# A change to a kernel

A Trainium2 kernel in Tile. Each change is traced through the code before it is run; then its result is given, and at the end why.

## The inputs

From the reference program:

~~~python
D_MODEL = 1024
BATCH = 1
SEQ = 512
DEPTH = 1
CHUNK = 64
N_MEM = 256
EPS = 1e-6
NEG_INF = -1e30
N_NORMS = 6
BRANCH_DIM = D_MODEL // 2
N_BRANCH = 3
HEAD_DIM = 64
A_Q_HEADS = BRANCH_DIM // HEAD_DIM
A_KV_HEADS = 2
A_GROUP = A_Q_HEADS // A_KV_HEADS
A_Q_DIM = A_Q_HEADS * HEAD_DIM
A_KV_DIM = A_KV_HEADS * HEAD_DIM
WINDOW = 128
WINDOW_CHUNKS = WINDOW // CHUNK
ATT_BLOCK = 128
SGU_CHUNK = 128
SGU_GROUPS = 4
SGU_DIM = BRANCH_DIM
SGU_GROUP_DIM = SGU_DIM // SGU_GROUPS
POOL_WINDOWS = (2, 4, 8, 16)
POOL_GROUPS = 4
POOL_DIM = BRANCH_DIM
POOL_GROUP_DIM = POOL_DIM // POOL_GROUPS
IN_SIZES = (A_Q_DIM, A_KV_DIM, A_KV_DIM, SGU_DIM, SGU_DIM, POOL_DIM, N_BRANCH * D_MODEL)
IN_DIM = A_Q_DIM + 2 * A_KV_DIM + 2 * SGU_DIM + POOL_DIM + N_BRANCH * D_MODEL
MEM_HEADS = 4
MEM_HEAD_DIM = 128
MEM_DIM = MEM_HEADS * MEM_HEAD_DIM
D_FF = 4 * D_MODEL
kernel_name = "hybrid_gated_parallel_streaming_trunk"
_drawn_inputs = setup_inputs
def setup_inputs(seed: int = 0) -> dict:
    key = jax.random.key(seed)
    ks = jax.random.split(key, 20)
    f32 = jnp.float32
    def dense(k, shape, fan_in):
        return jax.random.normal(k, shape, f32) * (fan_in ** -0.5)
    return {
        "x": jax.random.normal(ks[0], (BATCH, SEQ, D_MODEL), f32),
        "mem": jax.random.normal(ks[1], (BATCH, N_MEM, D_MODEL), f32),
        "g_norm": 1.0 + 0.1 * jax.random.normal(ks[2], (DEPTH, N_NORMS, D_MODEL), f32),
        "g_mem": 1.0 + 0.1 * jax.random.normal(ks[3], (DEPTH, D_MODEL), f32),
        "w_in": dense(ks[4], (DEPTH, D_MODEL, IN_DIM), D_MODEL),
        "attn_sinks": 0.5 * jax.random.normal(ks[5], (DEPTH, A_Q_HEADS), f32),
        "w_spatial": dense(ks[6], (DEPTH, SGU_GROUPS, SGU_CHUNK, SGU_CHUNK), SGU_CHUNK),
        "b_spatial": 1.0 + 0.1 * jax.random.normal(ks[7], (DEPTH, SGU_GROUPS, SGU_CHUNK), f32),
        "g_sgu": 1.0 + 0.1 * jax.random.normal(ks[8], (DEPTH, SGU_DIM), f32),
        "w_pool": dense(ks[9], (DEPTH, POOL_GROUPS, POOL_GROUP_DIM, POOL_GROUP_DIM), POOL_GROUP_DIM),
        "pool_scale": 1.0 + 0.1 * jax.random.normal(ks[10], (DEPTH, POOL_DIM), f32),
        "w_branch": dense(ks[11], (DEPTH, N_BRANCH, BRANCH_DIM, D_MODEL), BRANCH_DIM),
        "w_out": dense(ks[12], (DEPTH, D_MODEL, D_MODEL), D_MODEL),
        "w_q_mem": dense(ks[13], (DEPTH, D_MODEL, MEM_DIM), D_MODEL),
        "w_kv_mem": dense(ks[14], (DEPTH, D_MODEL, 2 * MEM_DIM), D_MODEL),
        "w_o_mem": dense(ks[15], (DEPTH, MEM_DIM, D_MODEL), MEM_DIM),
        "w_up": dense(ks[16], (DEPTH, D_MODEL, D_FF), D_MODEL),
        "w_down": dense(ks[17], (DEPTH, D_FF, D_MODEL), D_FF),
    }
def setup_inputs(seed=0):
    import zlib
    import numpy as np
    out = dict(_drawn_inputs(seed))
    spreads = {}
    factors = {'attn_sinks': 23.983}
    for name, (base, spread) in spreads.items():
        noise = np.random.default_rng([zlib.crc32(name.encode()), seed]).standard_normal(out[name].shape)
        drawn = base * np.exp(spread * noise) if base else spread * noise
        out[name] = __import__('jax').numpy.asarray(drawn.astype(out[name].dtype))
    for name, factor in factors.items():
        out[name] = (out[name] * factor).astype(out[name].dtype)
    return out
~~~

## The kernel

This version passes the check below.

~~~python
import math
from contextlib import ExitStack
import numpy as np
import concourse.bass as bass
import concourse.tile as tile
from concourse import mybir
from concourse._compat import with_exitstack
F32 = mybir.dt.float32
F32R = mybir.dt.float32r
AF = mybir.ActivationFunctionType
ALU = mybir.AluOpType
AX = mybir.AxisListType
P = 128
D = 1024
S = 512
NT = S // P
KD = D // P
HALF = 256
M = 256
EPS = 1e-6
NEG = -8e30
NSLOT, NHALF, NBIG = 45, 9, 8
WARM = 8
LAG = 2
FILL0 = 2
AHEAD = 4
NU0 = 2
UPK, UP0 = 4, 6
T_Q = 0
T_K = T_Q + 4
T_V = T_K + 1
T_SV = T_V + 1
T_SU = T_SV + 4
T_PC = T_SU + 4
T_GATE = T_PC + 4
T_BR = T_GATE + 24
T_OUT = T_BR + 12
T_QM = T_OUT + 8
T_KM = T_QM + 4
T_VM = T_KM + 4
T_OM = T_VM + 4
T_UP = T_OM + 4
T_DN = T_UP + 32
START = (T_K, T_V, T_Q)
N_W = T_DN + 32
C_ID, C_MA, C_M0, C_RC = 0, 128, 384, 640
C_N = 656
V_G, V_GM, V_PS = 0, 48, 56
V_N = 60
@with_exitstack
def trunk(ctx: ExitStack, tc: tile.TileContext, xT, memT, wst, cst, vec, rows, wsp, wpl, out):
    nc = tc.nc
    per = ctx.enter_context(tc.tile_pool(name="per", bufs=1))
    wp = ctx.enter_context(tc.tile_pool(name="wp", bufs=1))
    sl = ctx.enter_context(tc.tile_pool(name="sl", bufs=1))
    pp = ctx.enter_context(tc.tile_pool(name="pp", bufs=8, space=bass.MemoryType.PSUM))
    cs = per.tile([P, C_N], F32, name="cs")
    vc = per.tile([P, V_N], F32, name="vc")
    ident = cs[:, C_ID:C_ID + P]
    ones = per.tile([P, 1], F32, name="ones")
    mhalf = per.tile([P, 4], F32, name="mhalf")
    nc.vector.memset(ones, 1.0)
    nc.vector.memset(mhalf, -0.5)
    def slot(name, dt=F32, shape=None):
        return sl.tile(shape or [P, S], dt, name=name, tag="slot", bufs=NSLOT)
    def half(name):
        return sl.tile([P, HALF], F32, name=name, tag="half", bufs=NHALF)
    def tiny(name):
        return sl.tile([P, 4], F32, name=name, tag=name, bufs=3)
    def pair(name, shape=None):
        return slot(name + "h", F32R, shape), slot(name + "l", F32R, shape)
    def bank(name="ps"):
        return pp.tile([P, 512], F32, name=name, tag="ps")
    keep = tc.keep_in_program_order
    def mm(*args, **kw):
        keep(nc.tensor.matmul(*args, **kw))
    def turn(o, i):
        keep(nc.tensor.transpose(o, i, ident))
    wdma = {}
    def wtiles(i):
        return [wp.tile([P, 1024], dt, name=f"w{c}{i}", tag=f"w{c}", bufs=n)
                for c, dt, n in (("raw", F32, 2), ("hi", F32R, 8), ("lo", F32R, 8))]
    def wtile(i, fence=()):
        raw, hi, lo = wtiles(i)
        wdma[i] = nc.sync.dma_start(raw, wst[i]).ins
        with ExitStack() as c:
            for ins in fence:
                c.enter_context(tc.issue_after(ins))
            split(hi, lo, raw)
        return hi, lo
    def after(i, dst, src):
        with tc.issue_after(wdma[i]):
            nc.sync.dma_start(dst, src)
    def free(ins):
        return ins
    def split(hi, lo, src, order=free):
        return (order(nc.scalar.copy(hi, src)).ins,
                order(nc.vector.tensor_tensor(lo, src, hi.bitcast(F32), op=ALU.subtract)).ins)
    def split_scaled(hi, lo, src, g, order=free):
        order(nc.scalar.activation(hi, src, AF.Identity, scale=g))
        order(nc.vector.scalar_tensor_tensor(lo, src, g, hi.bitcast(F32), op0=ALU.mult, op1=ALU.subtract))
    def mm3(o, a, b, first, last):
        mm(o, lhsT=a[0], rhs=b[0], start=first, stop=False)
        mm(o, lhsT=a[0], rhs=b[1], start=False, stop=False)
        mm(o, lhsT=a[1], rhs=b[0], start=False, stop=last)
    def blk(w, j, n=P):
        return tuple(z[:, j * n:(j + 1) * n] for z in w)
    def cut(act, lo, hi):
        return tuple(z[:, lo:hi] for z in act)
    def halfcut(hf):
        return hf * HALF, (hf + 1) * HALF
    def gemm(w, act, j0, nk, ps, lo=0, hi=S):
        for k in range(nk):
            mm3(ps, blk(w, j0 + k), cut(act[k], lo, hi), k == 0, k == nk - 1)
    def sqacc(sacc, src, first, n, eng=None, order=free):
        if first:
            order(nc.scalar.activation(sacc, src, AF.Square))
        else:
            sq = half("sq") if n == HALF else slot("sq")
            order(nc.scalar.activation(sq, src, AF.Square))
            order((eng or nc.vector).tensor_tensor(sacc, sacc, sq, op=ALU.add))
    class Rstd:
        def __init__(self, sacc, n, dim=D):
            self.t = n // P
            ps = bank()
            for i in range(self.t):
                mm(ps[:, i:i + 1], lhsT=sacc[:, i * P:(i + 1) * P], rhs=ones, start=True, stop=True)
            ms, self.rs = tiny("ms"), sl.tile([P, 4], F32, name="rs", tag="rs", bufs=4)
            nc.vector.tensor_scalar(ms[:, :self.t], ps[:, :self.t], 1.0 / dim, EPS, op0=ALU.mult, op1=ALU.add)
            nc.gpsimd.tensor_tensor(self.rs[:, :self.t], ms[:, :self.t], mhalf[:, :self.t], op=ALU.pow)
        def spread(self):
            ps = bank()
            for i in range(self.t):
                mm(ps[:, i * P:(i + 1) * P], lhsT=self.rs[:, i:i + 1].broadcast_to([P, P]), rhs=ident,
                   start=True, stop=True)
            return ps[:, :self.t * P]
        def copied(self):
            n = self.t * P
            t = half("rb") if n == HALF else slot("rb")
            self.end = nc.vector.tensor_copy(t, self.spread()).ins
            return t
    mg = []
    with ExitStack() as c1:
        a = c1.enter_context(tc.tile_pool(name="a", bufs=1))
        warm, ps = slot("warm"), bank()
        nc.vector.memset(warm, 0.0)
        nc.scalar.activation(warm[:, P:2 * P], warm[:, :P], AF.Identity)
        for _ in range(WARM):
            mm(ps[:, :P], lhsT=warm[:, :P], rhs=warm[:, :P], start=True, stop=True)
        x0 = [slot(f"x0_{k}") for k in range(KD)]
        xg = [pair(f"xg{k}") for k in range(KD)]
        sink = a.tile([P, 8], F32, name="sink", tag="sink")
        nc.sync.dma_start(vc, vec)
        raw = {i: wtiles(START[i]) for i in range(3)}
        order = [("x", 0), ("w", 0, 0), ("w", 1, 0), ("x", 1), ("x", 2), ("x", 3), ("w", 0, 1), ("w", 1, 1), ("x", 4),
                 ("x", 5), ("x", 6), ("x", 7)]
        for o in order:
            if o[0] == "x":
                nc.sync.dma_start(x0[o[1]], xT[o[1] * P:(o[1] + 1) * P, :])
            else:
                c = slice(o[2] * 512, (o[2] + 1) * 512)
                nc.sync.dma_start(raw[o[1]][0][:, c], wst[START[o[1]], :, c])
        nc.sync.dma_start(raw[2][0], wst[START[2]])
        nc.sync.dma_start(cs, cst)
        nc.sync.dma_start(sink, rows[0:1, 0:8].broadcast_to([P, 8]))
        for o in order:
            if o[0] == "x":
                split_scaled(*xg[o[1]], x0[o[1]], vc[:, V_G + o[1]:V_G + o[1] + 1], keep)
            else:
                c = slice(o[2] * 512, (o[2] + 1) * 512)
                r, h, l = raw[o[1]]
                split(h[:, c], l[:, c], r[:, c], keep)
        sacc = slot("sacc")
        for k in range(KD):
            if k == 3:
                split(*raw[2][1:], raw[2][0], keep)
            sqacc(sacc, x0[k], k == 0, S, order=keep)
        def block(i, w=None, fence=()):
            ps = bank()
            gemm(w or wtile(i, fence), xg, 0, KD, ps)
            return ps
        def scaled(ps, name):
            t = slot(name)
            nc.vector.tensor_tensor(t, ps, rb0, op=ALU.mult)
            return t
        pk, pv = bank(), bank()
        for k in range(KD):
            for ps, w in ((pk, raw[0][1:]), (pv, raw[1][1:])):
                mm3(ps, blk(w, k), xg[k], k == 0, k == KD - 1)
        pq = [block(T_Q, raw[2][1:])]
        r0 = Rstd(sacc, S)
        pq.append(block(T_Q + 1))
        rb0 = r0.copied()
        vs = scaled(pv, "vs")
        kk = pair("k")
        split(*kk, scaled(pk, "ks"))
        vh, vl = pair("v", [P, NT, P])
        q = []
        for b in range(4):
            if b > 1:
                pq.append(block(T_Q + b))
            q.append(pair(f"q{b}"))
            qend = split(*q[b], scaled(pq[b], f"qs{b}"))
        def quad(name, dt=F32R):
            return a.tile([P, 4, S], dt, name=name, tag="y", bufs=4)
        yah, yal = quad("yah"), quad("yal")
        nsink = a.tile([P, 8], F32, name="nsink", tag="nsink")
        with tc.issue_after(r0.end):
            nc.vector.tensor_scalar_mul(nsink, sink, -1.0)
        units = [(n, h) for n in range(NT) for h in range(2)]
        prob, ptr, exps, ends, stats, maxed = {}, {}, [], {}, {}, {}
        def scores(i):
            n, h = units[i]
            r = slice(h * 64, (h + 1) * 64)
            ks = max(n - 1, 0) * P
            mo = C_MA if n else C_M0
            mask = cs[:, mo:mo + 256].unsqueeze(1).broadcast_to([P, 2, 256])
            prob[i] = [slot(f"s{i}{bp}", F32, [P, 2, 256]) for bp in range(2)]
            mx, ng, es, den, rd = (tiny(z) for z in ("mx", "ng", "es", "den", "rd"))
            for bp in range(2):
                ps = bank()
                for j in range(2):
                    b = 2 * bp + j
                    mm3(ps[:, j * 256:(j + 1) * 256], tuple(z[r, n * P:(n + 1) * P] for z in q[b]),
                        tuple(z[r, ks:ks + 256] for z in kk), True, True)
                nc.vector.tensor_tensor(prob[i][bp], ps.rearrange("p (j k) -> p j k", j=2), mask, op=ALU.add)
                nc.vector.tensor_reduce(mx[:, 2 * bp:2 * bp + 2], prob[i][bp], op=ALU.max, axis=AX.X)
            sk = sink[:, 4 * h:4 * h + 4]
            nc.vector.scalar_tensor_tensor(ng, mx, -0.125, nsink[:, 4 * h:4 * h + 4], op0=ALU.mult, op1=ALU.min)
            maxed[i] = nc.vector.tensor_tensor(es, sk, ng, op=ALU.add).ins
            for b in range(4):
                s = prob[i][b // 2][:, b % 2, :]
                nc.scalar.activation(s, s, AF.Exp, bias=ng[:, b:b + 1], scale=0.125, accum_out=den[:, b:b + 1])
            exps.append(nc.scalar.activation(es, es, AF.Exp).ins)
            stats[i] = es, den, rd
        def normalised(i):
            es, den, rd = stats[i]
            with tc.issue_after(maxed[min(i + 1, len(units) - 1)]):
                nc.vector.tensor_tensor(den, den, es, op=ALU.add)
                nc.vector.reciprocal(rd, den)
                for bp in range(2):
                    s = prob[i][bp]
                    nc.vector.tensor_tensor(s, s, rd[:, 2 * bp:2 * bp + 2].unsqueeze(2).broadcast_to([P, 2, 256]),
                                            op=ALU.mult)
        def turned(i):
            n, h = units[i]
            ptr[i] = []
            for kb in range(2 if n else 1):
                pt = bank()
                for b in range(4):
                    turn(pt[:, b * P:(b + 1) * P], prob[i][b // 2][:, b % 2, kb * P:(kb + 1) * P])
                ptr[i].append(pair(f"t{i}{kb}"))
                ends[i] = split(*ptr[i][kb], pt)
        def mixed(i):
            n, h = units[i]
            r = slice(h * 64, (h + 1) * 64)
            ks = max(n - 1, 0)
            po = bank()
            nb = len(ptr[i])
            for kb in range(nb):
                mm3(po, (vh[:, ks + kb, :], vl[:, ks + kb, :]), ptr[i][kb], kb == 0, kb == nb - 1)
            po4 = po[r].rearrange("p (b i) -> p b i", b=4)
            split(yah[r, :, n * P:(n + 1) * P], yal[r, :, n * P:(n + 1) * P], po4)
        def fence(j):
            i = j - FILL0 - AHEAD
            if i >= 0:
                return exps[min(i, len(exps) - 1)], maxed[min(i, len(exps) - 1)]
            return qend if j > 1 else (r0.end,)
        ssv = a.tile([P, NT], F32, name="ssv", tag="ssv")
        vn, wsv = [], []
        def vgate(t):
            if not wsv:
                wsv.extend(wtile(T_SV + i, fence(8 + NU0 + i)) for i in range(4))
            ps = bank()
            for k in range(KD):
                mm3(ps, cut(xg[k], t * P, (t + 1) * P), blk(wsv[k // 2], k % 2, 512), k == 0, k == KD - 1)
            vn.append(ps)
        def vgelu(t):
            gv = slot(f"gv{t}")
            nc.scalar.activation(gv, vn[t], AF.Gelu_apprx_tanh, scale=r0.rs[:, t:t + 1])
            nc.scalar.activation(slot("sq"), gv, AF.Square, accum_out=ssv[:, t:t + 1])
            vn[t] = gv
        u = {}
        def ugate(g):
            u[g] = scaled(block(T_SU + g, None, fence(8 + g)), f"u{g}")
        def ugelu(g):
            nc.scalar.activation(u[g], u[g], AF.Gelu_apprx_tanh)
        sg0 = [quad("sg0a", F32), quad("sg0b", F32)]
        def gate0(d):
            nc.vector.tensor_tensor(sg0[d // 4][:, d % 4, :], block(T_GATE + d, None, fence(d)), rb0, op=ALU.mult)
        fill = [lambda d=d: gate0(d) for d in range(KD)] + [lambda g=g: ugate(g) for g in range(NU0)] + [
            lambda t=t: vgate(t) for t in range(NT)]
        for i in range(len(units) + LAG):
            if i == 0:
                for _ in range(FILL0):
                    fill.pop(0)()
            if i < len(units):
                scores(i)
            if 1 <= i <= len(units):
                normalised(i - 1)
            if i >= LAG:
                turned(i - LAG)
            fill.pop(0)()
            if i == 0:
                pt = bank()
                for n in range(NT):
                    turn(pt[:, n * P:(n + 1) * P], vs[:, n * P:(n + 1) * P])
                split(vh, vl, pt.rearrange("p (n c) -> p n c", n=NT))
            if i >= LAG:
                mixed(i - LAG)
        while fill:
            fill.pop(0)()
        with tc.issue_after(exps[-1]):
            for t in range(NT):
                vgelu(t)
            for g in range(NU0):
                ugelu(g)
        with tc.issue_after(ends[len(units) - 1][0]):
            for i in range(2):
                nc.scalar.activation(sg0[i], sg0[i], AF.Sigmoid)
        bsp, gsg = slot("bsp", F32, [P, 4, P]), slot("gsg")
        wsT, wpool = slot("wsT", F32, [P, 4, P]), slot("wpool", F32, [P, 4, P])
        after(T_SV, gsg, rows[0:1, 520:1032].broadcast_to([P, 512]))
        after(T_SV, wsT, wsp)
        after(T_SV, bsp.rearrange("p g i -> p (g i)"), rows[0:1, 8:520].broadcast_to([P, 512]))
        nc.gpsimd.memset(wsT[64:128, :, 0:64], 0.0)
        msv, rsv = tiny("msv"), tiny("rsv")
        nc.vector.tensor_scalar(msv, ssv, 1.0 / 512, EPS, op0=ALU.mult, op1=ALU.add)
        nc.gpsimd.tensor_tensor(rsv, msv, mhalf, op=ALU.pow)
        for t in range(NT):
            nc.vector.scalar_tensor_tensor(vn[t], vn[t], rsv[:, t:t + 1], gsg, op0=ALU.mult, op1=ALU.mult)
        acc = {}
        def branch(n, y, sg):
            for d in range(KD):
                if d % 2 == 0:
                    w = wtile(T_BR + n * 4 + d // 2)
                ps = bank()
                gemm(w, y, 4 * (d % 2), 4, ps)
                if n == 0:
                    acc[d] = slot(f"acc{d}")
                    nc.vector.tensor_tensor(acc[d], sg[d], ps, op=ALU.mult)
                else:
                    nc.vector.tensor_tensor(sg[d], sg[d], ps, op=ALU.mult)
                    nc.vector.tensor_tensor(acc[d], acc[d], sg[d], op=ALU.add)
                if n == 2:
                    mg.append(pair(f"mg{d}"))
                    split(*mg[d], acc[d])
        def each(y):
            return [tuple(z[:, b, :] for z in y) for b in range(4)]
        branch(0, each((yah, yal)), [sg0[d // 4][:, d % 4, :] for d in range(KD)])
        yb = quad("ybh"), quad("ybl")
        yc = quad("ych"), quad("ycl")
        pl = {}
        def spatial(g):
            ps = bank()
            for n in range(NT):
                mm(ps[:, n * P:(n + 1) * P], lhsT=vn[n][:, g * P:(g + 1) * P], rhs=wsT[:, g, :], start=True, stop=True)
            t = slot(f"sp{g}")
            nc.vector.tensor_tensor(t.rearrange("p (n i) -> p n i", n=NT), ps.rearrange("p (n i) -> p n i", n=NT),
                                    bsp[:, g:g + 1, :].broadcast_to([P, NT, P]), op=ALU.add)
            nc.vector.tensor_tensor(t, t, u[g], op=ALU.mult)
            split(*each(yb)[g], t)
        def window(g):
            w = 2 << g
            c = cur = scaled(block(T_PC + g), f"c{g}")
            step = 1
            while step < w:
                nx = slot(f"c{g}_{step}")
                nc.vector.tensor_tensor(nx[:, step:], cur[:, step:], cur[:, :S - step], op=ALU.add)
                nc.scalar.copy(nx[:, :step], cur[:, :step])
                cur = nx
                step *= 2
            pl[g] = slot(f"pl{g}")
            nc.vector.tensor_tensor(cur[:, :w], cur[:, :w], cs[:, C_RC:C_RC + w], op=ALU.mult)
            nc.vector.tensor_tensor(pl[g][:, :w], cur[:, :w], c[:, :w], op=ALU.subtract)
            nc.vector.scalar_tensor_tensor(pl[g][:, w:], cur[:, w:], 1.0 / w, c[:, w:], op0=ALU.mult,
                                           op1=ALU.subtract)
        def pooled(g):
            ps = bank()
            mm(ps, lhsT=wpool[:, g, :], rhs=pl[g], start=True, stop=True)
            split_scaled(*each(yc)[g], ps, vc[:, V_PS + g:V_PS + g + 1])
        sg = []
        def gate(n, d):
            t = scaled(block(T_GATE + n * KD + d), f"sg{n}{d}")
            nc.scalar.activation(t, t, AF.Sigmoid)
            sg.append(t)
        for g in range(4):
            if g >= NU0:
                ugate(g)
                ugelu(g)
            if g > 0:
                spatial(g - 1)
        after(T_SU + 3, wpool, wpl)
        window(0)
        spatial(3)
        window(1)
        window(2)
        pooled(0)
        window(3)
        pooled(1)
        for d in range(KD):
            gate(1, d)
            if d in (0, 2):
                pooled(2 + d // 2)
        branch(1, each(yb), sg[:KD])
        for d in range(KD):
            gate(2, d)
        branch(2, each(yc), sg[KD:])
    x = [slot(f"x{k}") for k in range(KD)]
    for k in range(KD):
        after(T_BR + 9, x[k], xT[k * P:(k + 1) * P, :])
    def gvec(i, k):
        return vc[:, V_G + i * KD + k:V_G + i * KD + k + 1]
    class Boundary:
        def __init__(self, big, w0, act, nk, gi, xg):
            self.big, self.w0, self.act, self.nk, self.gi, self.xg = big, w0, act, nk, gi, xg
            self.ws, self.yg, self.sa, self.sb, self.r, self.rb, self.rx = ({} for _ in range(7))
        def block(self, hf, d0, d1):
            nk, per = self.nk, KD // self.nk
            for d in range(d0, d1):
                if hf == 0 and d % per == 0:
                    self.ws[d // per] = wtile(self.w0 + d // per)
                if d == 0:
                    self.sa[hf] = half("sa")
                if d % 4 == 0:
                    self.yg[hf, d // 4] = self.big(f"yg{hf}{d}")
            pss = {d: bank() for d in range(d0, d1)}
            for ks in ((0, nk - 1), (nk - 1, nk)):
                for d in range(d0, d1):
                    for k in range(*ks):
                        mm3(pss[d][:, :HALF], blk(self.ws[d // per], (d % per) * nk + k),
                            cut(self.act[k], *halfcut(hf)), k == 0, k == nk - 1)
            for d in range(d0, d1):
                ps = pss[d][:, :HALF]
                sqacc(self.sa[hf], ps, d == 0, HALF)
                nc.scalar.activation(self.yg[hf, d // 4][:, d % 4, :], ps, AF.Identity, scale=gvec(self.gi, d))
        def gemm(self, hf, d0=0, d1=KD):
            for d in range(d0, d1, 2):
                self.block(hf, d, d + 2)
        def sums(self, hf):
            self.r[hf] = Rstd(self.sa[hf], HALF)
        def norm(self, hf, d0=0, d1=KD):
            lo, hi = halfcut(hf)
            if d0 == 0:
                self.rb[hf] = self.r[hf].spread()
                self.sb[hf] = half("sb")
            rb = self.rb[hf]
            for d in range(d0, d1):
                yg, xs = self.yg[hf, d // 4][:, d % 4, :], x[d][:, lo:hi]
                nc.vector.tensor_tensor(yg, yg, rb, op=ALU.mult)
                nc.vector.tensor_tensor(xs, xs, yg, op=ALU.add)
                split_scaled(*cut(self.xg[d], lo, hi), xs, gvec(self.gi + 1, d))
                sqacc(self.sb[hf], xs, d == 0, HALF, nc.gpsimd)
        def xsums(self, hf):
            self.rx[hf] = Rstd(self.sb[hf], HALF)
    with ExitStack() as c2:
        m = c2.enter_context(tc.tile_pool(name="m", bufs=1))
        def big(name, dt=F32):
            return m.tile([P, 4, HALF], dt, name=name, tag="big", bufs=NBIG)
        ssm = half("ssm")
        mh = [(big(f"mh{i}", F32R), big(f"ml{i}", F32R)) for i in range(2)]
        mx = [tuple(z[:, k % 4, :] for z in mh[k // 4]) for k in range(KD)]
        for k in range(KD):
            t = half(f"mt{k}")
            after(T_BR + 9, t, memT[k * P:(k + 1) * P, :])
            split_scaled(*mx[k], t, vc[:, V_GM + k:V_GM + k + 1])
            sqacc(ssm, t, k == 0, M, nc.gpsimd)
        xm = [pair(f"xm{k}") for k in range(KD)]
        first = Boundary(big, T_OUT, mg, KD, 1, xm)
        first.gemm(0)
        first.gemm(1, 0, 2)
        first.sums(0)
        first.gemm(1, 2, 4)
        first.norm(0, 0, 4)
        rm = Rstd(ssm, M)
        first.gemm(1, 4, 6)
        first.norm(0, 4, 8)
        first.gemm(1, 6, 8)
        rbm = rm.copied()
        qm = [pair(f"qm{h}") for h in range(4)]
        wqm, rbx = [wtile(T_QM + h) for h in range(4)], {}
        def qsplit(hf, h, ps):
            t = half("qt")
            nc.vector.tensor_tensor(t, ps[:, :HALF], rbx[hf], op=ALU.mult)
            split(*cut(qm[h], *halfcut(hf)), t)
        pss = [bank() for _ in range(4)]
        for k in range(KD):
            for h in range(4):
                mm3(pss[h][:, :HALF], blk(wqm[h], k), cut(xm[k], 0, HALF), k == 0, k == KD - 1)
            if k == 1:
                first.sums(1)
            if k == 2:
                first.xsums(0)
            if k == 4:
                first.norm(1)
        rbx[0] = first.rx[0].copied()
        for h in range(4):
            qsplit(0, h, pss[h])
        km = [pair(f"km{h}", [P, 2, M]) for h in range(2)]
        def keys(h):
            ps = bank()
            gemm(wtile(T_KM + h), mx, 0, KD, ps[:, :M], 0, M)
            t = half("kt")
            nc.vector.tensor_tensor(t, ps[:, :M], rbm, op=ALU.mult)
            split(*(z[:, h % 2, :] for z in km[h // 2]), t)
        def queries(h):
            ps = bank()
            gemm(wqm[h], xm, 0, KD, ps[:, :HALF], HALF, S)
            if h == 0:
                rbx[1] = first.rx[1].copied()
            qsplit(1, h, ps)
        vm, wvm = [pair(f"vm{t}") for t in range(2)], []
        pvm = {}
        def values(t, k0, k1):
            if not wvm:
                wvm.extend(wtile(T_VM + i) for i in range(4))
            if k0 == 0:
                pvm[t] = bank()
            for k in range(k0, k1):
                mm3(pvm[t], cut(mx[k], t * P, (t + 1) * P), blk(wvm[k // 2], k % 2, 512), k == 0, k == KD - 1)
            if k1 == KD:
                split_scaled(*vm[t], pvm[t], rm.rs[:, t:t + 1])
        sc = 1.0 / math.sqrt(128.0)
        om = [pair(f"om{h}") for h in range(4)]
        sx, ptm, omend = {}, {}, {}
        def mscores(t):
            sx[t] = [bank() for _ in range(2)]
            for h in range(4):
                mm3(sx[t][h // 2][:, h % 2 * 256:(h % 2 + 1) * 256], cut(qm[h], t * P, (t + 1) * P),
                    tuple(z[:, h % 2, :] for z in km[h // 2]), True, True)
        def softmax(t):
            ng, den, rd = tiny("ng"), tiny("den"), tiny("rd")
            for hp in range(2):
                ps = sx[t][hp].rearrange("p (j k) -> p j k", j=2)
                hs = slice(2 * hp, 2 * hp + 2)
                s = sx[t][hp] = slot(f"sx{t}{hp}", F32, [P, 2, 256])
                nc.vector.tensor_reduce(ng[:, hs], ps, op=ALU.max, axis=AX.X)
                nc.vector.tensor_scalar_mul(ng[:, hs], ng[:, hs], -sc)
                for j in range(2):
                    h = 2 * hp + j
                    nc.scalar.activation(s[:, j, :], ps[:, j, :], AF.Exp, bias=ng[:, h:h + 1], scale=sc,
                                         accum_out=den[:, h:h + 1])
                nc.vector.reciprocal(rd[:, hs], den[:, hs])
                nc.vector.tensor_tensor(s, s, rd[:, hs].unsqueeze(2).broadcast_to([P, 2, 256]), op=ALU.mult)
        def mturned(t):
            hf, tt = divmod(t, 2)
            if tt == 0:
                ptm[hf] = [(big(f"pmh{hf}{kb}", F32R), big(f"pml{hf}{kb}", F32R)) for kb in range(2)]
            for kb in range(2):
                pt = bank()
                for h in range(4):
                    turn(pt[:, h * P:(h + 1) * P], sx[t][h // 2][:, h % 2, kb * P:(kb + 1) * P])
                split(*(z[:, :, tt * P:(tt + 1) * P] for z in ptm[hf][kb]), pt.rearrange("p (h i) -> p h i", h=4))
        def mmixed(hf):
            for h in range(4):
                po = bank()
                for kb in range(2):
                    mm3(po[:, :HALF], cut(vm[kb], h * P, (h + 1) * P), tuple(z[:, h, :] for z in ptm[hf][kb]),
                        kb == 0, kb == 1)
                omend[hf] = split(*cut(om[h], *halfcut(hf)), po[:, :HALF])
        xf = [pair(f"xf{k}") for k in range(KD)]
        second = Boundary(big, T_OM, om, 4, 3, xf)
        for h in range(4):
            keys(h)
            if h == 2:
                first.xsums(1)
        queries(0)
        queries(1)
        mscores(0)
        softmax(0)
        queries(2)
        queries(3)
        mscores(1)
        softmax(1)
        values(0, 0, 8)
        mturned(0)
        values(1, 0, 4)
        mturned(1)
        values(1, 4, 8)
        mscores(2)
        mmixed(0)
        softmax(2)
        mscores(3)
        softmax(3)
        second.gemm(0, 0, 4)
        mturned(2)
        second.gemm(0, 4, 6)
        mturned(3)
        second.gemm(0, 6, 8)
        mmixed(1)
        second.sums(0)
        second.gemm(1, 0, 2)
        second.norm(0, 0, 1)
        for d in range(2, KD, 2):
            second.gemm(1, d, d + 2)
            second.norm(0, d - 1, d + 1)
        second.norm(0, 7, 8)
        rel, rbf = {}, {}
    with ExitStack() as c3:
        f = c3.enter_context(tc.tile_pool(name="f", bufs=1))
        def relu2(ps, i, lo, hi):
            if i not in rel:
                rel[i] = pair(f"r{i}")
            z = slot("z")
            n = hi - lo
            for hf in range(lo // HALF, hi // HALF):
                o = hf * HALF - lo
                nc.vector.tensor_tensor(z[:, o:o + HALF], ps[:, o:o + HALF], rbf[hf], op=ALU.mult)
            nc.vector.scalar_tensor_tensor(z[:, :n], z[:, :n], 0.0, z[:, :n], op0=ALU.max, op1=ALU.mult)
            split(*cut(rel[i], lo, hi), z[:, :n])
        wup = [wtile(T_UP + i, omend[0 if i < 2 else 1]) for i in range(UP0)]
        pss = [bank() for _ in range(UPK)]
        for k in range(KD):
            for j in range(UPK):
                mm3(pss[j][:, :HALF], blk(wup[j], k), cut(xf[k], 0, HALF), k == 0, k == KD - 1)
            if k == 2:
                second.sums(1)
            if k == 3:
                second.xsums(0)
            if k == 4:
                second.norm(1)
        for j in range(UPK, UP0):
            pss.append(bank())
            gemm(wup[j], xf, 0, KD, pss[j][:, :HALF], 0, HALF)
            if j == UPK:
                rbf[0] = second.rx[0].copied()
                for i in range(UPK):
                    relu2(pss[i], i, 0, HALF)
            relu2(pss[j], j, 0, HALF)
        for j in range(UP0):
            ps = bank()
            gemm(wup[j], xf, 0, KD, ps[:, :HALF], HALF, S)
            if j == 0:
                second.xsums(1)
            if j == 1:
                rbf[1] = second.rx[1].copied()
                relu2(ps0, 0, HALF, S)
            if j > 0:
                relu2(ps, j, HALF, S)
            ps0 = ps
        def up(i0, i1):
            for i in range(i0, i1):
                ps = bank()
                gemm(wtile(T_UP + i), xf, 0, KD, ps)
                relu2(ps, i, 0, S)
        xt = [f.tile([P, D], F32, name=f"xt{t}") for t in range(NT)]
        ya = [f.tile([P, D], F32, name=f"ya{t}") for t in range(NT)]
        gy = [slot(f"gy{c}") for c in range(2)]
        def xturned(t):
            for c in range(2):
                pt = bank()
                for j in range(4):
                    turn(pt[:, j * P:(j + 1) * P], x[4 * c + j][:, t * P:(t + 1) * P])
                nc.scalar.copy(xt[t][:, c * 512:(c + 1) * 512], pt)
        def down(g, end=False):
            act = [rel[4 * g + k] for k in range(4)]
            ws = [wtile(T_DN + 4 * g + k) for k in range(4)]
            for t in range(NT):
                parts, ms = [], None
                for lo, hi in ((0, 512), (512, 768), (768, 1024)) if end and t == NT - 1 else ((0, 512), (512, 1024)):
                    n, yv = hi - lo, ya[t][:, lo:hi]
                    ps = bank()[:, :n]
                    for k in range(4):
                        mm3(ps, cut(act[k], t * P, (t + 1) * P), cut(ws[k], lo, hi), k == 0, k == 3)
                    if g == 0:
                        nc.scalar.copy(yv, ps)
                    else:
                        nc.vector.tensor_tensor(yv, yv, ps, op=ALU.add)
                    if end:
                        s2, m2 = tiny("s2")[:, 0:1], tiny("m2")[:, 0:1]
                        nc.scalar.activation(slot("sq")[:, :n], yv, AF.Square, scale=1.0 / 32, accum_out=s2)
                        yg = slot("yg")[:, :n]
                        nc.vector.tensor_tensor(yg, yv, gy[lo // 512][:, lo % 512:lo % 512 + n], op=ALU.mult)
                        if ms is None:
                            nc.vector.tensor_scalar_add(m2, s2, EPS)
                        else:
                            nc.vector.tensor_tensor(m2, s2, ms, op=ALU.add)
                        parts.append((lo, hi, yg))
                        ms = m2
                if end:
                    rs = tiny("rst")[:, 0:1]
                    nc.gpsimd.tensor_tensor(rs, ms, mhalf[:, 0:1], op=ALU.pow)
                    for lo, hi, yg in parts:
                        nc.vector.scalar_tensor_tensor(ya[t][:, lo:hi], yg, rs, xt[t][:, lo:hi], op0=ALU.mult,
                                                       op1=ALU.add)
                        if hi % 512 == 0:
                            c = slice(hi - 512, hi)
                            nc.sync.dma_start(out[t * P:(t + 1) * P, c], ya[t][:, c])
        up(UP0, 8)
        for c in range(2):
            after(T_UP + 7, gy[c], rows[0:1, 1032 + c * 512:1032 + (c + 1) * 512].broadcast_to([P, 512]))
        for g in range(8):
            down(g, g == 7)
            if g < 6:
                up(8 + 4 * g, 12 + 4 * g)
            if 1 <= g <= 4:
                xturned(g - 1)
def _stationary(w, cols):
    k = w.shape[0] // P
    return [np.ascontiguousarray(w[:, c].reshape(k, P, P).transpose(1, 0, 2)).reshape(P, k * P) for c in cols]
def _stream(w_in, w_branch, w_out, w_q_mem, w_kv_mem, w_o_mem, w_up, w_down):
    r = np.arange
    blocks = lambda o, n: [r(o + i * P, o + (i + 1) * P) for i in range(n)]
    heads = [np.concatenate([r(b * 64, b * 64 + 64), r((4 + b) * 64, (4 + b) * 64 + 64)]) for b in range(4)]
    moving = lambda w: [np.ascontiguousarray(w[2 * i * P:2 * (i + 1) * P].reshape(2, P, 512).transpose(1, 0, 2))
                        .reshape(P, 1024) for i in range(4)]
    pairs = lambda t: [np.concatenate(t[i:i + 2], axis=1) for i in range(0, len(t), 2)]
    t = _stationary(w_in, heads + blocks(512, 2))
    t += moving(w_in[:, 1280:1792])
    t += _stationary(w_in, blocks(768, 4))
    t += _stationary(w_in, blocks(1792, 4))
    t += _stationary(w_in, blocks(2304, 24))
    for n in range(3):
        wb = w_branch[n]
        if n == 0:
            wb = wb[np.concatenate(heads)]
        t += pairs(_stationary(wb, blocks(0, 8)))
    t += _stationary(w_out, blocks(0, 8))
    t += _stationary(w_q_mem, blocks(0, 4))
    t += _stationary(w_kv_mem, blocks(0, 4))
    t += moving(w_kv_mem[:, 512:])
    t += pairs(_stationary(w_o_mem, blocks(0, 8)))
    t += _stationary(w_up, blocks(0, 32))
    t += [w_down[i * P:(i + 1) * P] for i in range(32)]
    return np.stack(t)
def _constants():
    c = np.zeros((P, C_N), np.float32)
    c[:, C_ID:C_ID + P] = np.eye(P)
    q = np.arange(P)[:, None] // 64
    k = np.arange(256)[None, :] // 64
    c[:, C_MA:C_MA + 256] = np.where((k <= q + 2) & (k >= q), 0.0, NEG)
    c[:, C_M0:C_M0 + 256] = np.where(k <= q, 0.0, NEG)
    c[:, C_RC:C_RC + 16] = 1.0 / (np.arange(16) + 1.0)
    return c
def kernel(**inputs):
    import concourse.bacc as bacc
    from concourse.bass_utils import run_bass_kernel_spmd
    v = {k: np.asarray(a) for k, a in inputs.items()}
    cols = lambda a: a.reshape(-1, P).T
    w = {k: v[k][0] for k in ("w_in", "w_branch", "w_out", "w_q_mem", "w_kv_mem", "w_o_mem", "w_up", "w_down")}
    arrays = {
        "xT": np.ascontiguousarray(v["x"][0].T),
        "memT": np.ascontiguousarray(v["mem"][0].T),
        "wst": _stream(**w),
        "cst": _constants(),
        "vec": np.ascontiguousarray(np.concatenate(
            [cols(v["g_norm"][0]), cols(v["g_mem"][0]), cols(v["pool_scale"][0])], axis=1)),
        "rows": np.concatenate([v["attn_sinks"][0], v["b_spatial"][0].reshape(-1), v["g_sgu"][0],
                                v["g_norm"][0, 5]])[None, :],
        "wsp": np.ascontiguousarray(v["w_spatial"][0].transpose(2, 0, 1)),
        "wpl": np.ascontiguousarray(v["w_pool"][0].transpose(1, 0, 2)),
    }
    nc = bacc.Bacc("TRN2", target_bir_lowering=False, num_devices=1)
    args = [nc.dram_tensor(k, a.shape, mybir.dt.from_np(a.dtype), kind="ExternalInput").ap()
            for k, a in arrays.items()]
    args.append(nc.dram_tensor("out", (S, D), F32, kind="ExternalOutput").ap())
    with tile.TileContext(nc) as tc:
        trunk(tc, *args)
    r = run_bass_kernel_spmd(nc, [arrays], core_ids=[0])
    return r.results[0]["out"][None]
~~~

## The check

Each version is built for the chip and then run in the instruction-level simulator with its race detector on. The run must end, and the outputs must be finite and agree with the reference within bounds. A version can fail by a data race, a semaphore race, a deadlock, NaN or inf, wrong values, a read of memory that it has not written, or a refusal by the build. The simulator fills memory that was never written with NaN and refuses most reads of bytes that still belong to an earlier tile. Tile gives a tile its slot at its first write; tiles of one tag take their slots in the order in which the code first writes them, while other ready work may be reordered; a deadlock over slots is found when the kernel is built.

## Change 1, to the kernel above

~~~diff
--- before.py
+++ after.py
@@ -19,13 +19,14 @@
 M = 256
 EPS = 1e-6
 NEG = -8e30
-NSLOT, NHALF, NBIG = 45, 9, 8
+NSLOT, NHALF, NBIG = 29, 9, 8
 WARM = 8
 LAG = 2
 FILL0 = 2
 AHEAD = 4
 NU0 = 2
 UPK, UP0 = 4, 6
+NPAIR = 4
 T_Q = 0
 T_K = T_Q + 4
 T_V = T_K + 1
@@ -69,6 +70,8 @@
         return sl.tile([P, 4], F32, name=name, tag=name, bufs=3)
     def pair(name, shape=None):
         return slot(name + "h", F32R, shape), slot(name + "l", F32R, shape)
+    def pair_of(pool, name):
+        return tuple(pool.tile([P, S], F32R, name=name + z, tag="act", bufs=2 * KD) for z in "hl")
     def bank(name="ps"):
         return pp.tile([P, 512], F32, name=name, tag="ps")
     keep = tc.keep_in_program_order
@@ -148,7 +151,7 @@
         for _ in range(WARM):
             mm(ps[:, :P], lhsT=warm[:, :P], rhs=warm[:, :P], start=True, stop=True)
         x0 = [slot(f"x0_{k}") for k in range(KD)]
-        xg = [pair(f"xg{k}") for k in range(KD)]
+        xg = [pair_of(a, f"xg{k}") for k in range(KD)]
         sink = a.tile([P, 8], F32, name="sink", tag="sink")
         nc.sync.dma_start(vc, vec)
         raw = {i: wtiles(START[i]) for i in range(3)}
@@ -465,7 +468,7 @@
             after(T_BR + 9, t, memT[k * P:(k + 1) * P, :])
             split_scaled(*mx[k], t, vc[:, V_GM + k:V_GM + k + 1])
             sqacc(ssm, t, k == 0, M, nc.gpsimd)
-        xm = [pair(f"xm{k}") for k in range(KD)]
+        xm = [pair_of(m, f"xm{k}") for k in range(KD)]
         first = Boundary(big, T_OUT, mg, KD, 1, xm)
         first.gemm(0)
         first.gemm(1, 0, 2)
@@ -595,19 +598,17 @@
             second.gemm(1, d, d + 2)
             second.norm(0, d - 1, d + 1)
         second.norm(0, 7, 8)
-        rel, rbf = {}, {}
     with ExitStack() as c3:
         f = c3.enter_context(tc.tile_pool(name="f", bufs=1))
+        dr = c3.enter_context(tc.tile_pool(name="dr", bufs=1, space=bass.MemoryType.DRAM))
+        rel = {}
         def relu2(ps, i, lo, hi):
-            if i not in rel:
-                rel[i] = pair(f"r{i}")
-            z = slot("z")
-            n = hi - lo
-            for hf in range(lo // HALF, hi // HALF):
-                o = hf * HALF - lo
-                nc.vector.tensor_tensor(z[:, o:o + HALF], ps[:, o:o + HALF], rbf[hf], op=ALU.mult)
-            nc.vector.scalar_tensor_tensor(z[:, :n], z[:, :n], 0.0, z[:, :n], op0=ALU.max, op1=ALU.mult)
-            split(*cut(rel[i], lo, hi), z[:, :n])
+            g, a, j = i // 8, i % 8 // 4, i % 4
+            if (g, a) not in rel:
+                rel[g, a] = f.tile([P, NPAIR, S], F32, name=f"r{g}{a}", tag="r", bufs=2)
+            z = rel[g, a][:, j, lo:hi]
+            nc.scalar.activation(z, ps[:, :hi - lo], AF.Relu)
+            nc.scalar.activation(z, z, AF.Square)
         wup = [wtile(T_UP + i, omend[0 if i < 2 else 1]) for i in range(UP0)]
         pss = [bank() for _ in range(UPK)]
         for k in range(KD):
@@ -619,82 +620,173 @@
                 second.xsums(0)
             if k == 4:
                 second.norm(1)
+        for i in range(UPK):
+            relu2(pss[i], i, 0, HALF)
         for j in range(UPK, UP0):
-            pss.append(bank())
-            gemm(wup[j], xf, 0, KD, pss[j][:, :HALF], 0, HALF)
-            if j == UPK:
-                rbf[0] = second.rx[0].copied()
-                for i in range(UPK):
-                    relu2(pss[i], i, 0, HALF)
-            relu2(pss[j], j, 0, HALF)
+            ps = bank()
+            gemm(wup[j], xf, 0, KD, ps[:, :HALF], 0, HALF)
+            relu2(ps, j, 0, HALF)
         for j in range(UP0):
             ps = bank()
             gemm(wup[j], xf, 0, KD, ps[:, :HALF], HALF, S)
             if j == 0:
                 second.xsums(1)
-            if j == 1:
-                rbf[1] = second.rx[1].copied()
-                relu2(ps0, 0, HALF, S)
-            if j > 0:
-                relu2(ps, j, HALF, S)
-            ps0 = ps
+            relu2(ps, j, HALF, S)
+        rq = [per.tile([P, 4], F32, name=f"rq{hf}") for hf in range(2)]
+        rq32 = [per.tile([P, 4], F32, name=f"rqs{hf}") for hf in range(2)]
+        for hf in range(2):
+            r = second.rx[hf].rs[:, :2]
+            nc.vector.tensor_tensor(rq[hf][:, :2], r, r, op=ALU.mult)
+            nc.vector.tensor_scalar_mul(rq32[hf][:, :2], rq[hf][:, :2], 1.0 / 32)
         def up(i0, i1):
             for i in range(i0, i1):
                 ps = bank()
                 gemm(wtile(T_UP + i), xf, 0, KD, ps)
                 relu2(ps, i, 0, S)
-        xt = [f.tile([P, D], F32, name=f"xt{t}") for t in range(NT)]
-        ya = [f.tile([P, D], F32, name=f"ya{t}") for t in range(NT)]
-        gy = [slot(f"gy{c}") for c in range(2)]
+        xd = dr.tile([S, D], F32, name="xd")
+        def whole(name):
+            return f.tile([P, 1024], F32, name=name, tag="q", bufs=8)
         def xturned(t):
+            xs = whole(f"xs{t}")
             for c in range(2):
                 pt = bank()
                 for j in range(4):
                     turn(pt[:, j * P:(j + 1) * P], x[4 * c + j][:, t * P:(t + 1) * P])
-                nc.scalar.copy(xt[t][:, c * 512:(c + 1) * 512], pt)
+                nc.scalar.copy(xs[:, c * 512:(c + 1) * 512], pt)
+            nc.sync.dma_start(xd[t * P:(t + 1) * P, :], xs)
+        ORDER = (1, 7, 5, 6, 4, 3, 2)
+        acc = {}
+        gy = []
+        def sub(o, p, q):
+            nc.vector.tensor_tensor(o, p, q, op=ALU.subtract)
+        def add(o, p, q):
+            nc.vector.tensor_tensor(o, p, q, op=ALU.add)
         def down(g, end=False):
-            act = [rel[4 * g + k] for k in range(4)]
-            ws = [wtile(T_DN + 4 * g + k) for k in range(4)]
-            for t in range(NT):
-                parts, ms = [], None
-                for lo, hi in ((0, 512), (512, 768), (768, 1024)) if end and t == NT - 1 else ((0, 512), (512, 1024)):
-                    n, yv = hi - lo, ya[t][:, lo:hi]
-                    ps = bank()[:, :n]
-                    for k in range(4):
-                        mm3(ps, cut(act[k], t * P, (t + 1) * P), cut(ws[k], lo, hi), k == 0, k == 3)
+            q = {}
+            for n, ab in enumerate(((0, 0), (0, 1), (1, 1), (1, 0))):
+                for pp in range(2):
+                    i = T_DN + 8 * g + 2 * n + pp
+                    q[ab, pp] = whole(f"q{ab[0]}{ab[1]}")
+                    wdma[i] = nc.sync.dma_start(q[ab, pp], wst[i]).ins
+            ra, rb = rel[g, 0], rel[g, 1]
+            a0, a1 = ra[:, :, :HALF], ra[:, :, HALF:]
+            b0, b1 = rb[:, :, :HALF], rb[:, :, HALF:]
+            s1, s3 = (f.tile([P, NPAIR, HALF], F32, name=z, tag="s", bufs=2) for z in ("sx", "sy"))
+            def ready(i):
+                if i == 7:
+                    sub(s3, a0, a1)
+                    for pp in range(2):
+                        sub(q[(0, 0), pp], q[(0, 1), pp], q[(0, 0), pp])
+                        sub(q[(0, 1), pp], q[(1, 1), pp], q[(0, 1), pp])
+                if i == 5:
+                    add(s1, a1, b1)
+                if i == 6:
+                    sub(s1, s1, a0)
+                    for pp in range(2):
+                        sub(q[(0, 0), pp], q[(1, 1), pp], q[(0, 0), pp])
+                if i == 4:
+                    for pp in range(2):
+                        sub(q[(0, 0), pp], q[(0, 0), pp], q[(1, 0), pp])
+                if i == 3:
+                    sub(s1, b0, s1)
+                first = {1: a0, 2: b0, 3: s1, 4: b1, 5: s1, 6: s1, 7: s3}[i]
+                second = {1: (0, 0), 2: (1, 0), 3: (1, 1), 4: (0, 0), 5: (0, 0), 6: (0, 0), 7: (0, 1)}[i]
+                act = tuple(wp.tile([P, NPAIR, HALF], F32R, name=f"a{z}{i}", tag=f"w{z}", bufs=8) for z in ("hi", "lo"))
+                split(*act, first)
+                ws = []
+                for pp in range(2):
+                    w = tuple(wp.tile([P, 1024], F32R, name=f"b{z}{i}", tag=f"w{z}", bufs=8) for z in ("hi", "lo"))
+                    split(*w, q[second, pp])
+                    ws.append(w)
+                return act, ws
+            def product(i, act, ws, tb, lo=0, hi=512):
+                ps = bank()[:, :hi - lo]
+                for j in range(NPAIR):
+                    mm3(ps, tuple(z[:, j, tb * P:(tb + 1) * P] for z in act),
+                        cut(ws[j // 2], j % 2 * 512 + lo, j % 2 * 512 + hi), j == 0, j == NPAIR - 1)
+                return ps
+            for i in ORDER:
+                act, ws = ready(i)
+                if end and i in (5, 3):
+                    for t in (2, 3) if i == 5 else (0, 1):
+                        xt[t] = whole(f"xt{t}")
+                        nc.sync.dma_start(xt[t], xd[t * P:(t + 1) * P, :])
+                for tb in range(2):
                     if g == 0:
-                        nc.scalar.copy(yv, ps)
-                    else:
-                        nc.vector.tensor_tensor(yv, yv, ps, op=ALU.add)
+                        acc[i, tb] = (slot(f"m{i}{tb}") if i not in (1, 7) else
+                                      f.tile([P, S], F32, name=f"m{i}{tb}", tag="m", bufs=4))
+                        nc.scalar.copy(acc[i, tb], product(i, act, ws, tb))
+                        continue
+                    if end and i == 2 and tb == 1:
+                        for lo, hi in ((0, 256), (256, 512)):
+                            z = acc[i, tb][:, lo:hi]
+                            add(z, z, product(i, act, ws, tb, lo, hi))
+                            rows_of(0, tb, 0, lo, hi)
+                        finish(0, tb)
+                        continue
+                    z = acc[i, tb]
+                    ps = product(i, act, ws, tb)
+                    (sub if end and i == 4 else add)(z, z, ps)
                     if end:
-                        s2, m2 = tiny("s2")[:, 0:1], tiny("m2")[:, 0:1]
-                        nc.scalar.activation(slot("sq")[:, :n], yv, AF.Square, scale=1.0 / 32, accum_out=s2)
-                        yg = slot("yg")[:, :n]
-                        nc.vector.tensor_tensor(yg, yv, gy[lo // 512][:, lo % 512:lo % 512 + n], op=ALU.mult)
-                        if ms is None:
-                            nc.vector.tensor_scalar_add(m2, s2, EPS)
-                        else:
-                            nc.vector.tensor_tensor(m2, s2, ms, op=ALU.add)
-                        parts.append((lo, hi, yg))
-                        ms = m2
-                if end:
-                    rs = tiny("rst")[:, 0:1]
-                    nc.gpsimd.tensor_tensor(rs, ms, mhalf[:, 0:1], op=ALU.pow)
-                    for lo, hi, yg in parts:
-                        nc.vector.scalar_tensor_tensor(ya[t][:, lo:hi], yg, rs, xt[t][:, lo:hi], op0=ALU.mult,
-                                                       op1=ALU.add)
-                        if hi % 512 == 0:
-                            c = slice(hi - 512, hi)
-                            nc.sync.dma_start(out[t * P:(t + 1) * P, c], ya[t][:, c])
+                        combine(i, tb)
+        def combine(i, tb):
+            p = {n: acc[n, tb] for n in ORDER}
+            if i == 1:
+                add(p[2], p[2], p[1])
+                add(p[6], p[6], p[1])
+            if i == 6:
+                add(p[7], p[7], p[6])
+                sub(p[4], p[7], p[4])
+                add(p[7], p[7], p[5])
+                rows_of(1, tb, 1, 0, 512)
+                add(p[5], p[5], p[6])
+                add(p[3], p[3], p[5])
+            if i == 4:
+                rows_of(1, tb, 0, 0, 512)
+                finish(1, tb)
+            if i == 3:
+                rows_of(0, tb, 1, 0, 512)
+            if i == 2:
+                rows_of(0, tb, 0, 0, 512)
+                finish(0, tb)
+        RESULT = {(0, 0): 2, (0, 1): 3, (1, 0): 4, (1, 1): 7}
+        state = {}
+        def rows_of(hf, tb, c, lo, hi):
+            y = acc[RESULT[hf, c], tb][:, lo:hi]
+            s2, m2 = tiny("s2")[:, 0:1], tiny("m2")[:, 0:1]
+            nc.scalar.activation(slot("sq")[:, :hi - lo], y, AF.Square, scale=rq32[hf][:, tb:tb + 1], accum_out=s2)
+            yg = slot("yg")[:, :hi - lo]
+            nc.vector.tensor_tensor(yg, y, gy[c][:, lo:hi], op=ALU.mult)
+            ms, parts = state.get((hf, tb), (None, []))
+            if ms is None:
+                nc.vector.tensor_scalar_add(m2, s2, EPS)
+            else:
+                add(m2, s2, ms)
+            state[hf, tb] = m2, parts + [(c, lo, hi, yg)]
+        xt = {}
+        def finish(hf, tb):
+            t = 2 * hf + tb
+            ms, parts = state[hf, tb]
+            rs, rr = tiny("rst")[:, 0:1], tiny("rr")[:, 0:1]
+            nc.gpsimd.tensor_tensor(rs, ms, mhalf[:, 0:1], op=ALU.pow)
+            nc.vector.tensor_tensor(rr, rs, rq[hf][:, tb:tb + 1], op=ALU.mult)
+            for c, lo, hi, yg in parts:
+                y = acc[RESULT[hf, c], tb]
+                nc.vector.scalar_tensor_tensor(y[:, lo:hi], yg, rr, xt[t][:, c * 512 + lo:c * 512 + hi],
+                                               op0=ALU.mult, op1=ALU.add)
+                if hi == 512:
+                    nc.sync.dma_start(out[t * P:(t + 1) * P, c * 512:(c + 1) * 512], y)
         up(UP0, 8)
-        for c in range(2):
-            after(T_UP + 7, gy[c], rows[0:1, 1032 + c * 512:1032 + (c + 1) * 512].broadcast_to([P, 512]))
-        for g in range(8):
-            down(g, g == 7)
-            if g < 6:
-                up(8 + 4 * g, 12 + 4 * g)
-            if 1 <= g <= 4:
-                xturned(g - 1)
+        for t in range(NT):
+            xturned(t)
+        for g in range(4):
+            if g == 3:
+                gy.extend(slot(f"gy{c}") for c in range(2))
+                for c in range(2):
+                    after(T_UP + 31, gy[c], rows[0:1, 1032 + c * 512:1032 + (c + 1) * 512].broadcast_to([P, 512]))
+            down(g, g == 3)
+            if g < 3:
+                up(8 + 8 * g, 16 + 8 * g)
 def _stationary(w, cols):
     k = w.shape[0] // P
     return [np.ascontiguousarray(w[:, c].reshape(k, P, P).transpose(1, 0, 2)).reshape(P, k * P) for c in cols]
@@ -721,7 +813,11 @@
     t += moving(w_kv_mem[:, 512:])
     t += pairs(_stationary(w_o_mem, blocks(0, 8)))
     t += _stationary(w_up, blocks(0, 32))
-    t += [w_down[i * P:(i + 1) * P] for i in range(32)]
+    for g in range(4):
+        for a, b in ((0, 0), (0, 1), (1, 1), (1, 0)):
+            for pp in range(2):
+                ks = [8 * g + 4 * a + 2 * pp + j for j in range(2)]
+                t.append(np.concatenate([w_down[k * P:(k + 1) * P, b * 512:(b + 1) * 512] for k in ks], axis=1))
     return np.stack(t)
 def _constants():
     c = np.zeros((P, C_N), np.float32)
~~~

### Trace

1. Hunks in order.
- `NSLOT` 45 → 29; `NPAIR = 4` is new.
- `pair_of` makes two [128,512] F32R tiles, tag "act", `bufs=16`, in a given pool.
- `xg` moves from tag "slot" to pool `a`; `xm` moves to pool `m`.
- `relu2` writes Relu then Square into `rel[g, a]` ([128,4,512] F32, tag "r", 2 bufs); the `rbf` scaling goes. A DRAM pool `dr` is new.
- `rq`, `rq32` in `per` come from `second.rx[hf].rs`.
- `xturned` stages through tag "q" (8 bufs) into `xd`.
- `down` becomes seven Strassen-Winograd products: tags "q", "s", "m", "whi", "wlo", ten "slot" accumulators; `combine`, `rows_of`, `finish` are new.
- `_stream` reorders `w_down` into quadrants.

2. Does SBUF hold the new layout? Per partition: `wp` is 2·4+8·4+8·4 = 72 KiB. "slot" drops from 90 to 58 KiB. Pools `a` and `m` each gain 16·2 = 32 KiB, so those phases total what they did before. Pool `f` held 32 KiB (`xt`, `ya`); now r 16 + q 32 + s 8 + m 8 = 64 KiB, against 32 KiB freed from "slot". The net growth is the four tiny `rq` tiles. Phase `m` (big 32 + act 32) and phase `f` are both 64 KiB. In bytes: 73728 + 59392 + 9216 (half) + 65536 = 207872, plus `per` (2624 + 240 + small tiles, about 3.1 KB) and about 13 tiny tags of 3 bufs (about 1.3 KB at 32 B padding): about 212300, under about 212,800. It fits narrowly.

3. Do 29 slots serve phase `a`? In the old code `xg` held 16 of the 45 slots from the start until `gate(2, 7)`, which left 29 for the others. After that, `branch(2)` needs `acc` 8 + `sg` 8 = 16 and adds `mg` pairs. Each d frees `sg[d]` at the add and `acc[d]` at the split, and takes 2. The count peaks near 17, then settles at `mg` 16. `x` adds 8: 24.

4. Phase `m`, first boundary. Live: `mg` 16 + `x` 8 = 24 until `first.gemm(1, 6, 8)`. `xm` now lives in "act". `rm.copied()` uses "half". `qm[0..3]` (8 slots) are first written at `qsplit(0, h)`, after `mg` is last read. Live: 8 + 8 = 16.

5. Phase `m`, attention. Previously `xm` freed its 16 slots after `queries(3)`; now nothing comes back, and `xf = [pair(f"xf{k}")...]` is still in "slot". Running count: x 8, qm 8, km 4 = 20. `softmax(0)` +2 = 22, `softmax(1)` +2 = 24, `vm[0]` +2 = 26. `mturned(0)` frees 2: 24; `mturned(1)`: 22; `vm[1]`: 24. `mmixed(0)` writes `om`, 8 slots: 32 if `qm` is still fully live.

6. Is `qm` live then? `mscores(t)` reads `cut(qm[h], ...)` for all four h and both `km`. `mscores(3)` stands after `mmixed(0)` in the code, and every matmul goes through `keep(nc.tensor.matmul(...))`, so TensorE runs `mmixed(0)`'s matmuls before `mscores(3)`'s. At `mmixed(0)`, 24 are live and 5 free. `om0` h,l take 25, 26; `om1` 27, 28; `om2h` 29. `om2l` finds none free. Candidates for release: `x` (read in phase `f`), `qm` and `km` (read by `mscores(3)`), `vm` and `om` (read by `mmixed(1)` and later). Only `qm` and `km` can go, after `mscores(3)`.

7. Can `mscores(3)` run while `om2l` waits? It needs `qm`, `km` (written) and two PSUM banks. Banks held at that point: `sx[2]` 2, because `softmax(2)` must write `slot("sx20")`, which stands behind `om3l` in the tag's write order. `po` for h=2 and h=3: 2 more, waiting for their splits. The `po` of h=0,1, the `pt` banks and `pvm[1]` are freed. That is 4 of 8 held, so `mscores(3)` gets its 2 banks and runs. It frees `qm` 8 + `km` 4. The matmuls of `mmixed(0)` wait on no slot. The suspicion closes at this point: after it, x 8, vm 4, om 8, sx2 2, sx3 2 = 24.

8. Second boundary, `xf`. `mturned(2)`, `mturned(3)` free 4: 20. `mmixed(1)` frees `vm`: x 8 + om 8 = 16. `second.norm(0, ...)` first writes `xf[d]`, 2 slots per d, 16 in all: 8 + 8 + 16 = 32 > 29. `om` is released only after the last `second.gemm(1, 6, 8)`. Order: gemm(1,0,2); norm d=0 (18); gemm(1,2,4); d=1,2 (22); gemm(1,4,6); d=3,4 (26); gemm(1,6,8); d=5,6 (30 if `om` were live). The matmuls of gemm(1,6,8) precede d=5 in the code and depend on no `xf` slot, so a waiting `xf` tile cannot keep `om` from freeing: in code order 18 after it, then d=5,6,7 give 24. In code order the peak is 26.

9. Phase `f` slots. x 8 + xf 16 = 24; `xturned(0..3)` then frees `x`: 16. `xf` stays until `up(24, 32)`. `down(0)` takes `slot(f"m{i}{tb}")` for i in 5,6,4,3,2: 10, total 26. At g=3 `xf` is gone: 10 + `gy` 2 + `yg`/`sq` a few. Under 29.

10. Tag "q", 8 bufs. Each `down` fills all 8. At the end, `xt[2]`, `xt[3]` are written after `ready(5)`. `q[(0,1)]` is last read by the split in `ready(7)`, freeing 2. `xt[0]`, `xt[1]` come after `ready(3)`: `q[(0,0)]` was last read in `ready(4)`, and `q[(1,1)]` in `ready(3)`. `xd` is a pool tile, written in `xturned` before these reads. Tag "r": `rel[g+1, 0]` waits for `ready(6)` of `down(g)` and `rel[g+1, 1]` for `ready(2)`, and both precede `up` in the code.

11. Tags "whi"/"wlo": `wup` holds 6, freed before `down`; each `ready` takes 3 per tag, all [128,1024]-sized. Tiny "m2", 3 bufs: i=6 leaves two live (tb 0,1); i=4 tb0 takes the third, and `finish` frees both of tb0's; likewise i=3, i=2. The last split (two `rows_of`) holds three at most, and the add frees the older.

12. Algebra, A11=a0, A12=b0, A21=a1, A22=b1. S1=a1+b1, S2=S1−a0, S3=a0−a1, S4=b0−S2. T1=B12−B11 is formed before `q[(0,1)]` becomes T3=B22−B12; T2=B22−T1; T4=T2−B21. Products: 1=a0·B11 (split before the overwrite), 7=S3·T3, 5=S1·T1, 6=S2·T2, 4=b1·T4, 3=S4·B22, 2=b0·B21. All match the standard scheme.

13. Is `combine` consistent with the order in the last group? At i=1: p2+=p1, p6+=p1, with their last products added later; both are linear. At i=6: p7=U3; p4=U3−p4(partial), then `sub` of the last P4 gives C21; p7+=p5 gives C22; p5=U4; p3+=U4, last P3 added gives C12. `RESULT` maps 2,3,4,7 accordingly. Token tile is `2*hf+tb`.

14. Scale. relu(r·z)² = r²·relu(z)² for r>0, so `rq`=r². The Square with `scale=rq32` gives Σ(r²y)²/1024; `rr = rs·rq`. `rs[:, :2]` is indexed by tb within the half. "rs" has 4 bufs, and `second.rx[0]`, `rx[1]` stay live only until `rq` is written. `xt`, `state`, `RESULT` are bound before `down(3)` runs; `wdma[T_UP + 31]` exists after `up(24, 32)`.

15. Weighing. No fault is certain. The tightest places are the "slot" count at `mmixed(0)`, closed by `mscores(3)` getting banks while `om2l` waits, and the SBUF total, some hundred bytes under the limit. Winograd rounding on split fp32 should stay small. The forecast is a pass, with a slot deadlock or lack of space as the remaining risk.

Verdict before the run: it passes the check (chance of passing: 62 in 100).

### Result

The version passed the check. It also gave the right result on a Trainium2 chip.

## Why change 1 passed

A near version deadlocked:

~~~text
DeadlockException: Deadlock detected!
Tile q11_6948 (needed by I-6949, InstDMACopy from kernel.py::670) is waiting for a slot of tag 'q' of pool 'f' (bufs=8); all of that tag's slots are held by q00_6940, q00_6942, q01_6944, q01_6946, xt0_6932, xt1_6934, xt2_6936, xt3_6938.
If the tiles on a line above must be live at the same time, raise bufs= for their tag or give some of them another tag.
  line 853, in kernel: with tile.TileContext(nc) as tc:
~~~

From that version to this one:

~~~diff
--- before.py
+++ after.py
@@ -708,4 +708,8 @@
             for i in ORDER:
                 act, ws = ready(i)
+                if end and i in (5, 3):
+                    for t in (2, 3) if i == 5 else (0, 1):
+                        xt[t] = whole(f"xt{t}")
+                        nc.sync.dma_start(xt[t], xd[t * P:(t + 1) * P, :])
                 for tb in range(2):
                     if g == 0:
@@ -781,8 +785,4 @@
                 for c in range(2):
                     after(T_UP + 31, gy[c], rows[0:1, 1032 + c * 512:1032 + (c + 1) * 512].broadcast_to([P, 512]))
-                for t in range(NT):
-                    for c in range(2):
-                        xt[t] = xt.get(t) or whole(f"xt{t}")
-                    after(T_UP + 31, xt[t], xd[t * P:(t + 1) * P, :])
             down(g, g == 3)
             if g < 3:
~~~

The tightest place that a run exposes is tag "q", `bufs=8`. Each `down` loads eight quadrant tiles into it, and the last group also needs four `xt` tiles there.

In the near version the four `xt[t]` were loaded before `down(g, g == 3)`. The message lists the holders: `xt0_6932` to `xt3_6938`, two `q00` and two `q01`, eight in all, with `q11_6948` waiting. None can be released. `q01` is last read by the split in `ready(7)`, after `sub(q[(0, 1), pp], q[(1, 1), pp], q[(0, 1), pp])`, which needs `q11`. `q00` lives until `ready(4)`, and `xt` until `finish`. Tile found this while building, so no program resulted.

The passing version writes `xt` under `if end and i in (5, 3)`. With `ORDER = (1, 7, 5, 6, 4, 3, 2)`, `xt[2]` and `xt[3]` follow `ready(5)` and take the two `q01` slots: 6 + 2 = 8 live. `finish(1, tb)` first reads them at i = 4. `xt[0]` and `xt[1]` follow `ready(3)`, when `q00` has been free since `ready(4)`.

The rule: a tile holds its slot from first write to its last read or write, so when all of a tag's slots are held, at least one release must not depend on a tile still waiting for that tag. It comes from the message and the code, not from a skill page.

The trace in hindsight. Step 10 decided it: it matched each `xt` pair to the quadrant slots freed before it. Step 15 did not rank that place among the risks.

At least two steps are false in detail. Step 2, "The net growth is the four tiny `rq` tiles": tag "rr", 3 bufs, is also new. Step 11, "`finish` frees both of tb0's": `add(m2, s2, ms)` last reads the older `m2`, and `finish` reads only the newer.

Step 2 guessed 32 B padding and left out `sink`, `nsink` and `ssv` in pool `a`. Steps 6 and 7 rested on the unprinted `keep_in_program_order`.

The successful build settles the SBUF fit and the "slot" count at `mmixed(0)`; the check settles the rounding for these inputs.

To carry over. When a change adds long-lived tiles to a tag whose `bufs` another step already fills, find each holder's last read or write and check, for every tile of that tag and not only the new ones, that when it finds all slots held at least one holder's release needs no further slot of that tag.
